# A change to a kernel

A Trainium2 kernel in raw Bass. Each change is traced through the code before it is run; then its result is given, and at the end why.

## The inputs

From the reference program:

~~~python
D_MODEL = 1024
BATCH = 1
SEQ = 1024
DEPTH = 1
DEC_BATCH = 8
DEC_SEQ = 1
PAST_LEN = 512
PAGE_SIZE = 128
BR_WIDTH = 512
N_BRANCH = 4
DN_HEADS = 4
DN_DK = 128
DN_DV = 128
DN_QKV = 2 * DN_HEADS * DN_DK + DN_HEADS * DN_DV
DN_CHUNK = 64
CONV_W = 4
LRU_WIDTH = 512
LRU_BLOCKS = 8
LRU_BW = LRU_WIDTH // LRU_BLOCKS
LRU_C = 8.0
FOX_HEADS = 4
FOX_HD = 128
Q_BLOCK = 128
FOX_F_BIAS = 3.0
MEM_TOKENS = 256
MEM_HEADS = 4
MEM_HD = 128
EPS = 1e-6
F32 = jnp.float32
IN_SIZES = (
    DN_QKV, DN_HEADS * DN_DV, DN_HEADS, DN_HEADS,
    LRU_WIDTH, LRU_WIDTH,
    FOX_HEADS * FOX_HD, FOX_HEADS * FOX_HD, FOX_HEADS * FOX_HD, FOX_HEADS, FOX_HEADS * FOX_HD,
    MEM_HEADS * MEM_HD, MEM_HEADS * MEM_HD,
    N_BRANCH * D_MODEL)
IN_OFFSETS = tuple(int(o) for o in np.cumsum(IN_SIZES)[:-1])
N_IN = int(sum(IN_SIZES))
FOX_F_OFF = int(sum(IN_SIZES[:9]))
kernel_name = 'hybrid_gdn_rglru_fox_mem_step'
~~~

The reference program's inputs, by name, type and shape:

~~~text
x_prompt: float32 [1, 1024, 1024]
x_sample: float32 [8, 1, 1024]
cache_fox_k: float32 [1, 40, 128, 4, 128]
cache_fox_v: float32 [1, 40, 128, 4, 128]
cache_fox_logf: float32 [1, 40, 128, 4]
cache_mem_k: float32 [1, 8, 256, 4, 128]
cache_mem_v: float32 [1, 8, 256, 4, 128]
state_dn: float32 [1, 8, 4, 128, 128]
state_dn_conv: float32 [1, 8, 3, 1536]
state_lru_h: float32 [1, 8, 512]
state_lru_conv: float32 [1, 8, 3, 512]
page_table: int32 [8, 4]
mem_prompt: float32 [1, 256, 1024]
norm_w: float32 [1, 1024]
w_in: float32 [1, 1024, 10252]
b_in: float32 [1, 10252]
dn_conv_w: float32 [1, 4, 1536]
dn_A_log: float32 [1, 4]
dn_dt_bias: float32 [1, 4]
dn_onorm_w: float32 [1, 128]
lru_conv_w: float32 [1, 4, 512]
lru_conv_b: float32 [1, 512]
lru_w_r: float32 [1, 8, 64, 64]
lru_b_r: float32 [1, 512]
lru_w_i: float32 [1, 8, 64, 64]
lru_b_i: float32 [1, 512]
lru_lambda: float32 [1, 512]
fox_qn_w: float32 [1, 128]
fox_kn_w: float32 [1, 128]
mem_norm_w: float32 [1, 1024]
w_mem_kv: float32 [1, 1024, 1024]
mem_qn_w: float32 [1, 128]
mem_kn_w: float32 [1, 128]
w_branch: float32 [1, 4, 512, 1024]
w_out: float32 [1, 1024, 1024]
~~~

## The kernel

This version passes the check below. Parts that the changes do not touch are left out, as marked.

~~~python
from contextlib import ExitStack, contextmanager
import concourse.bass as bass
from concourse import mybir
F32 = mybir.dt.float32
F32R = mybir.dt.float32r
I32 = mybir.dt.int32
I8 = mybir.dt.int8
ALU = mybir.AluOpType
ACT = mybir.ActivationFunctionType
AX = mybir.AxisListType
P = 128
D = 1024
KD = D // P
SEQ = 1024
NB = 8
TOK = SEQ + NB
G3 = TOK // 3
TT8 = SEQ // P
H = 4
# ... lines 20 to 23 left out
MEM = 256
# ... lines 25 to 33 left out
_o = 0
for _n, _w in (("dn_qkv", 1536), ("dn_z", 512), ("dn_b", 4), ("dn_a", 4), ("lru_x", 512), ("lru_g", 512),
               ("fq", 512), ("fk", 512), ("fv", 512), ("ff", 4), ("fg", 512), ("mq", 512), ("mg", 512),
               ("gate", 4096)):
# ... lines 38 to 41 left out
for _n, _w in (("dn_qkv", 12), ("dn_z", 4), ("lru_x", 4), ("lru_g", 4), ("fq", 4), ("fk", 4), ("fv", 4),
               ("fg", 4), ("mq", 4), ("mg", 4), ("gate", 32)):
# ... lines 44 to 48 left out
for _n, _w in (("dn_conv_w", 48), ("lru_conv_w", 16), ("lru_conv_b", 4), ("lru_b_r", 4), ("lru_b_i", 4),
               ("lru_lambda", 4), ("fox_qn_w", 1), ("mem_qn_w", 1), ("dn_onorm_w", 1), ("norm_w", 8),
               ("mem_norm_w", 8)):
# ... lines 52 to 54 left out
class Steps:
    def __init__(self, eng, sem, state):
        self.eng, self.sem, self.state = eng, sem, state
# ... lines 58 to 72 left out
    for _ in range(3):
# ... lines 74 to 88 left out
class Kernel:
    def __init__(self, nc, ins, outs, ctx):
        self.nc, self.i, self.o, self.ctx = nc, ins, outs, ctx
        sb = lambda n, s, d=F32: ctx.enter_context(nc.sbuf_tensor(n, s, d))
        sem = lambda n: ctx.enter_context(nc.semaphore(n))
        self.hH, self.hL = sb("hH", [P, KD, TOK], F32R), sb("hL", [P, KD, TOK], F32R)
        self.raw = sb("w_raw", [P, 2, KD, P])
        self.wH, self.wL = sb("wH", [P, 2, KD, P], F32R), sb("wL", [P, 2, KD, P], F32R)
        self.ident = sb("ident", [P, P])
        self.ones = sb("ones", [P, 1])
        self.bias, self.hbias = sb("bias", [P, NBROW]), sb("half_bias", [P, NBROW])
        self.par, self.hpar = sb("par", [P, NPROW]), sb("half_par", [P, NPROW])
        self.TK = sb("token_scalars", [P, TT8, 3, H])
        self.knw, self.mknw = sb("fox_kn_bc", [P, P]), sb("mem_kn_bc", [P, P])
        self.qnw, self.mqnw = sb("fox_qn_bc", [P, P]), sb("mem_qn_bc", [P, P])
        self.alpha = sb("decode_alpha_beta", [P, 2, H, NB])
        self.convs = sb("lru_states", [P, H, 32])
        self.vdec = sb("decode_values", [P, H, NB])
        self.ps = ctx.enter_context(nc.psum_tensor("ps", [P, 8, 512], F32))
        self.merged = sb("merged", [P, KD, TOK])
        self.dn_space = ExitStack()
        at = nc.sbuf_base
# ... lines 111 to 122 stand in the diff
        self.stored, self.n_stored = sem("states_stored"), 0
        self.states_stored = self.stored
        self.y_out = [sem(f"y_out{q}") for q in range(6)]
        self.stage, self.block, self.left = [], None, lambda eng: None
    def sem(self, name):
        s = self.nc.alloc_semaphore(name=name)
        self.stage.append(s)
        return s
# ... lines 131 to 150 left out
    def gate_buffer(self, name):
        at = self.nc.sbuf_base
        with self.nc.sbuf_tensor(name, [P, H, TOK], F32) as G:
# ... lines 154 to 158 left out
    def G(self, eng):
# ... lines 160 to 162 left out
    def store(self, eng, dst, src):
        eng.dma_start(dst, src).then_inc(self.stored, 16)
        self.n_stored += 16
    def plan(self, src, nk, evac, base=None):
        if base is None:
            base = 3 - self.tiles[-1][3] if self.tiles else 0
        self.tiles.append((src, nk, evac, base))
    def plan_in(self, name, n, evac="act", base=None):
        for t in range(n):
            a = OFF[name] + t * P
            self.plan(self.i["w_in"][0, :, a:a + P].rearrange("(k p) c -> p k c", p=P), KD, evac, base)
# ... lines 174 to 196 stand in the diff
        b = self.tiles[t][3]
        return self.ps[:, b:b + 3, 0:G3]
    def emptied(self, t):
        kind = self.tiles[t][2]
        n = sum(1 for x in self.tiles[:t + 1] if x[2] == kind)
        return (self.evac_act if kind == "act" else self.evac_dve), n
    def project_step(self, pe, t, xH, xL, k, groups=3, cols=G3):
        _, nk, _, b = self.tiles[t]
        if k == 0:
            pe.wait_ge(self.w_lo, t + 1)
            before = [u for u in range(t) if self.tiles[u][3] == b]
            if before:
                pe.wait_ge(*self.emptied(before[-1]))
# ... lines 210 to 222 left out
def setup(K):
# ... lines 224 to 231 left out
    with ExitStack() as c:
        sb = lambda n, s, d=F32: c.enter_context(nc.sbuf_tensor(n, s, d))
        X = sb("x_rows", [P, TT8 + 1, D])
        SQ = sb("x_square", [P, D])
# ... lines 236 to 238 left out
        ST = sb("state_rows", [24, 1536])
# ... lines 240 to 242 left out
        by_act, by_dve = (K.sem("x_scaled_" + x) for x in ("act", "dve"))
# ... lines 244 to 250 left out
        rows = lambda ap: ap.rearrange("(r p) -> r p", p=P)
# ... lines 252 to 406 left out
        K.left, K.h_ready = left, ready
# ... lines 408 to 411 left out
    def __init__(self, K, sb):
        M = self.M
        self.K = K
        self.W, self.WH, self.WL = sb("sw", [P, KD, M]), sb("swH", [P, KD, M], F32R), sb("swL", [P, KD, M], F32R)
        self.col = sb("sw_cols", [M, 8])
        self.Z = K.merged[0:M, KD - 1]
        token = lambda n: sb(n, [P, TT8 + 1, M])
        self.T, self.T1, self.U, self.S, self.S2, self.VT = (token(n) for n in (
            "s_z", "s_neg", "s_exp", "s_ratio", "s_square", "s_values"))
        self.FAC, self.PRE, self.EX = sb("s_factor", [P, M]), sb("s_before", [P, TT8, H]), sb("s_decode", [NB, M])
        self.TRI, self.ALL = sb("s_upto", [P, P]), sb("s_all", [P, P])
        self.ROWS = sb("s_rows", [TT8 * 3 * H, P])
        self.N = {x: K.sem("small_" + x) for x in
                  ("loaded", "prep", "split", "done", "z", "t1", "u", "val", "beta", "tr", "cum", "moved", "rowT",
                   "out", "rows_out")}
        self.turned = K.ps[:, self.BANK, 0:(TT8 + 1) * M].rearrange("p (t c) -> p t c", c=M)
        self.sums = K.ps[:, self.BANK, 128:128 + TT8 * 2 * H].rearrange("p (t c) -> p t c", c=2 * H)
        self.rows = K.ps[0:TT8 * 3 * H, self.BANK, 256:256 + P]
# ... lines 430 to 455 left out
        K, VT, EX, rows_out = self.K, self.VT, self.EX, self.N["rows_out"]
# ... lines 457 to 523 left out
        K, N = self.K, self.N
# ... lines 525 to 532 left out
        K, N, M = self.K, self.N, self.M
# ... lines 534 to 543 left out
        K, N = self.K, self.N
# ... lines 545 to 559 left out
def conv_tiles(K, t0, n, name, states, par, silu, OUT, tag, tail, masks=None, squares=0, small=False, side=None,
# ... lines 561 to 565 left out
    before, block = K.left, K.block
    K.stores(tag)
    XL, conv = tail.XL, tail.conv
    with ExitStack() as c:
# ... lines 570 to 572 left out
        SQ = sb("_sq", [P, 2, SEQ]) if squares else None
# ... lines 574 to 578 left out
        if True:
# ... lines 580 to 640 left out
            def _(dve):
# ... lines 642 to 646 left out
                for j in range(n + 1):
# ... lines 648 to 651 left out
                    if j < n:
# ... lines 653 to 664 left out
                        for k in range(PAD):
                            v.wait()
                            v.step(dve.scalar_tensor_tensor(y, x[:, k:k + SEQ], tap(k, j), y, ALU.mult, ALU.add))
                            ins = dve.scalar_tensor_tensor(ys, st[:, k], tap(k, j), ys, ALU.mult, ALU.add)
# ... lines 669 to 706 left out
        K.left = left
class ConvTail:
    BANK = 7
    def __init__(self, K, sb, tag, n, prompt_out, sample_out):
        self.K, self.n, self.outs = K, n, (prompt_out, sample_out)
        self.XL, self.XR = sb(tag + "_last", [P, n, CONV - 1 + NB]), sb(tag + "_last_rows", [CONV - 1 + NB, n * P])
        self.conv, self.turned, self.moved = (K.sem(tag + x) for x in ("_conv", "_last_turned", "_last_moved"))
        self.stored = K.sem(tag + "_last_stored")
    def pe(self, pe, r):
        K = self.K
# ... lines 717 to 728 left out
        K = self.K
# ... lines 730 to 733 left out
class Side:
    def left(self, eng): pass
    def sync_first(self, sp): pass
# ... lines 737 to 746 left out
    def dve_part(self, dve, j): pass
    def dve_last(self, dve): pass
# ... lines 749 to 755 stand in the diff
    with ExitStack() as c:
        sb = lambda n_, s, d=F32: c.enter_context(nc.sbuf_tensor(tag + n_, s, d))
        TH = sb("_gth", [P, TOK])
        th, silu = K.sem(tag + "_gth"), K.sem(tag + "_silu")
        out = [K.sem(f"{tag}_g_out{q}") for q in range(2)] if spill is not None else None
        if True:
            @block.sync
            def _(sp):
                def put(j):
                    sp.wait_ge(silu, j + 1)
                    sp.dma_start(spill[j], G[:, slot(j)]).then_inc(out[j % 2], 16)
                K.loads(sp, t0 + 2)
                before(sp)
                if fetch:
                    dst, src, sem = fetch
                    sp.dma_start(dst[:], src.rearrange("j p t -> p j t")).then_inc(sem, 16)
                if side:
                    side.sync_first(sp)
                for j in range(2):
# ... lines 775 to 795 stand in the diff
                for j in range(4):
                    t = t0 + j
                    if j == 0 and fresh is False:
                        before(act)
# ... lines 800 to 802 left out
                    if spill is not None and j >= 2:
                        act.wait_ge(out[j % 2], 16)
                    b = BROW[name] + j
                    act.activation(G[:, slot(j)].rearrange("p (a b) -> p a b", a=3), K.psum(t), ACT.Identity,
# ... lines 807 to 810 left out
                    act.wait_ge(*K.emptied(t))
                    if j == 0:
                        before(act)
# ... lines 814 to 819 stand in the diff
            def _(dve):
                before(dve)
                if side:
                    side.dve_first(dve)
                for j in range(4):
                    if side:
                        side.dve_part(dve, j)
# ... lines 827 to 832 stand in the diff
            def _(pe):
                for j in range(4):
# ... lines 835 to 838 left out
        def left(eng):
            eng.wait_ge(silu, 4)
# ... lines 841 to 845 left out
        K.left = left
class BranchIn:
    def __init__(self, K, tag, gate, SRC, LO, loaded=None):
        self.G, self.H = gate
        self.SRC, self.L, self.loaded = SRC, LO, loaded
        self.prod, self.hi, self.lo = K.sem(tag + "_prod"), K.sem(tag + "_br_hi"), K.sem(tag + "_br_lo")
    def dve_product(self, dve, j):
        if self.loaded is not None and j == 0:
            dve.wait_ge(self.loaded, 16)
        dve.tensor_tensor(self.SRC[:, j], self.G[:, j], self.SRC[:, j], ALU.mult).then_inc(self.prod, 1)
    def act_hi(self, act, j):
        act.wait_ge(self.prod, j + 1)
        act.activation(self.H[:, j], self.SRC[:, j], ACT.Identity).then_inc(self.hi, 1)
    def dve_lo(self, dve, j):
        dve.wait_ge(self.hi, j + 1)
        dve.tensor_tensor(self.L[:, j], self.SRC[:, j], self.H[:, j].bitcast(F32), ALU.subtract).then_inc(self.lo, 1)
# ... lines 862 to 869 stand in the diff
        self.TH = sb(f"m{n}_th", [P, self.NT, TOK])
        self.summed = K.sem(f"m{n}_summed")
        self.gate_in = [K.sem(f"m{n}_gate_in{q}") for q in range(self.NT)]
        self.branch = [t0 + len(here) + d for d in range(KD)]
        self.end = self.branch[-1] + 1
        self.away = [d for d in range(KD) if d not in here]
    def free(self, eng, d):
        if d >= self.NT:
            eng.wait_ge(*self.K.emptied(self.branch[d - self.NT]))
            if not self.first:
                eng.wait_ge(self.summed, d - self.NT + 1)
    def sync(self, sp, each=None):
        K = self.K
# ... lines 883 to 893 left out
        if self.fetch:
            dst, src, sem = self.fetch
            sp.dma_start(dst[:], src.rearrange("j p t -> p j t")).then_inc(sem, 16)
        if self.late:
            self.late.late_sync(sp)
    def pool(self, pool, upto):
        self.K.split_lo(pool, upto)
    def act(self, act, upto, each=None):
        K, t0 = self.K, self.t0
# ... lines 903 to 909 stand in the diff
            b = BROW["gate"] + KD * self.n + d
            act.activation(self.TH[:, d].rearrange("p (a b) -> p a b", a=3), K.psum(t0 + x), ACT.Tanh, scale=0.5,
                           bias=K.hbias[:, b:b + 1]).then_inc(K.evac_act, 1)
            K.split_hi(act, t0 + x + 3)
        for d in range(KD):
            K.split_hi(act, min(self.branch[d] + 2, upto))
            if self.late and d == 1:
                self.late.late_act(act)
            if self.nxt and 2 <= d < 2 + H:
                self.nxt.act_hi(act, d - 2)
            if each:
                each(act, d)
    def dve(self, dve, each=None):
        K, NT, TH = self.K, self.NT, self.TH
        self.before(dve)
# ... lines 925 to 931 stand in the diff
        for d in range(KD):
            t = self.branch[d]
            if d in self.here:
                dve.wait_ge(*K.emptied(self.t0 + self.here.index(d)))
# ... lines 936 to 938 left out
            o = K.merged[:, d] if self.first else TH[:, d % NT]
# ... lines 940 to 942 left out
            if not self.first:
                dve.wait_ge(*K.emptied(t))
                dve.tensor_tensor(K.merged[:, d], K.merged[:, d], o, ALU.add).then_inc(self.summed, 1)
# ... lines 946 to 952 left out
        K = self.K
# ... lines 954 to 960 left out
def merge_branch(K, t0, n, br, here, **how):
    nc = K.nc
    with ExitStack() as c:
        m = Merge(K, lambda n_, s: c.enter_context(nc.sbuf_tensor(n_, s, F32)), t0, n, br, here, **how)
        block = K.block
        if True:
            @block.sync
            def _(sp):
                m.sync(sp)
            @block.gpsimd
            def _(pool):
                m.pool(pool, m.end + 1)
            @block.scalar
            def _(act):
                m.act(act, m.end + 1)
            @block.vector
            def _(dve):
                m.dve(dve)
            @block.tensor
            def _(pe):
                m.pe(pe)
        def left(eng):
            eng.wait_ge(*K.emptied(m.branch[-1]))
            if not m.first:
                eng.wait_ge(m.summed, KD)
            if m.nxt:
                eng.wait_ge(m.nxt.lo, H)
            if m.fetch:
                eng.wait_ge(m.fetch[2], 16)
            if m.late:
                m.late.late_left(eng)
        K.left = left
def merge_and_output(K, t0, br, here):
    nc, i = K.nc, K.i
    HALF = D // 2
    NX = len(K.y_out)
    units = [(e, t) for e in range(2) for t in range(TT8 + 1)]
    rows_of = lambda t: P if t < TT8 else NB
    bank = lambda u: (u + 6) % 8
    with ExitStack() as c:
        sb = lambda n_, s, d=F32: c.enter_context(nc.sbuf_tensor(n_, s, d))
        m = Merge(K, sb, t0, 3, br, here)
        half = lambda x: x.rearrange("p j t -> p (j t)")[:, 0:KD * HALF].rearrange("p (k c) -> p k c", k=KD)
        WH = [sb("o_wH", [P, KD, HALF], F32R)[:], half(br.L[:])]
        at = nc.sbuf_base
# ... lines 1006 to 1010 left out
        X = m.TH[:].rearrange("p s t -> p (s t)")[:, 0:NX * HALF].rearrange("p (s c) -> p s c", s=NX)
# ... lines 1012 to 1014 left out
        if True:
            @block.sync
            def _(sp):
                def load(u):
# ... lines 1019 to 1021 left out
                    src = i["x_prompt"][0, t * P:(t + 1) * P] if t < TT8 else i["x_sample"][:, 0]
# ... lines 1023 to 1116 left out
    def __init__(self, K, sb):
        self.LO, self.UP = sb("dn_lo", [P, 7, P], I8), sb("dn_up", [P, 7, P], I8)
        self.NEGM, self.STR, self.SEL = (sb(n, [P, P]) for n in ("dn_negm", "dn_strict", "dn_last"))
        self.made, self.n = K.sem("dn_masks"), 0
# ... lines 1121 to 1146 left out
class UnitFactors(Side):
    N_SUMS = 2 * H * TT8
    def __init__(self, K, kept, c):
        nc = K.nc
        n = self.N_SUMS
        self.K = K
        self.RN, self.GC = kept
        self.rows_in = K.sem("dn_rows_in")
        tmp = lambda n_, s: c.enter_context(nc.sbuf_tensor("u" + n_, s, F32))
        self.SS, self.TM, self.RB = tmp("_ss", [P, n]), tmp("_tm", [P, n]), tmp("_rows_in", [P, 2, H, TT8])
        self.ROWS = tmp("_rows", [n, P])
        self.DS, self.DR, self.DM = (tmp(x, [NB, 2, H]) for x in ("_d_ss", "_d_rn", "_d_tm"))
        self.N = {x: K.sem("unit_" + x) for x in ("read", "rn", "tr", "moved", "out", "d_tr", "d_sq", "d_rows")}
    def sync_part(self, sp, j):
        K, N = self.K, self.N
# ... lines 1162 to 1168 left out
        K, cols = self.K, slice(ch * CH, (ch + 1) * CH)
        for q, src in enumerate((K.d_rows[ch, 0], K.d_unit[0:H, cols], K.d_unit[H:2 * H, cols])):
# ... lines 1171 to 1175 left out
    def dve_first(self, dve):
        K, N = self.K, self.N
        v = K.V(dve)
        flat = lambda x: x[:].rearrange("p r h t -> p (r h t)")
        half = self.N_SUMS // 2
# ... lines 1181 to 1191 left out
        K, N, R, DS, DR, DM = self.K, self.N, self.R, self.DS, self.DR, self.DM
# ... lines 1193 to 1202 left out
    def pe_part(self, pe, j, k):
        K, N = self.K, self.N
        if (j, k) == (1, 0):
            pe.wait_ge(N["rn"], 1)
            pe.transpose(K.ps[0:self.N_SUMS, 7, 0:P], self.RB[:].rearrange("p r h t -> p (r h t)"), K.ident[:]
                         ).then_inc(N["tr"], 1)
# ... lines 1209 to 1214 left out
    def act_before(self, act, j):
        K, N = self.K, self.N
        if j == 1:
            act.wait_ge(N["tr"], 1)
# ... lines 1219 to 1222 left out
class DeltaOut:
    def __init__(self, K, sb):
        self.GATE, self.KN = sb("d_gate", [P, 2, TOK]), sb("d_kn", [P, H, P])
        self.spilled = [K.sem(f"dn_gate_out{q}") for q in range(2)]
        self.n = [0, 0]
    def sync_end(self, sp):
        for q in range(2):
# ... lines 1230 to 1236 stand in the diff
        self.GZ = tmp("_z_slots", [P, 2, TOK])
        self.X = tmp("_x", [P, 2, D])
        self.MH, self.ML = (c.enter_context(K.nc.sbuf_tensor(x, [P, KD, MEM], F32R)) for x in ("memH", "memL"))
        self.KV = tmp("_kv", [P, 2 * H, MEM])
        self.SQ = self.KV[:, 0:H].rearrange("p h m -> p (h m)")
# ... lines 1242 to 1247 stand in the diff
            sp.dma_start(self.X[:, t], self.K.i["mem_prompt"][0, t * P:(t + 1) * P]).then_inc(self.Y["in"], 16)
    def act_before(self, act, j):
        super().act_before(act, j)
        Y = self.Y
        if j == 0:
            act.wait_ge(Y["in"], 32)
            for t in range(2):
                act.activation(self.SQ, self.X[:, t], ACT.Square, accum_out=self.M[0][:, t:t + 1]
                               ).then_inc(Y["sq"], 1)
                act.wait_ge(Y["sq"], t + 1)
        if j == 2:
            for k in range(KD):
                act.wait_ge(Y["tr"], k + 1)
                act.activation(self.MH[:, k], self.K.ps[:, 6 + k % 2, 0:MEM], ACT.Identity, scale=self.w(k)
                               ).then_inc(Y["hi"], 1)
# ... lines 1263 to 1266 left out
    def left(self, eng):
        eng.wait_ge(self.N["out"], 32)
        eng.wait_ge(self.Y["lo"], KD)
        eng.wait_ge(self.tail.stored, 32)
    def dve_part(self, dve, j):
        super().dve_part(dve, j)
        K, Y = self.K, self.Y
# ... lines 1274 to 1282 left out
        if j == 2:
            for k in range(KD):
                dve.wait_ge(Y["hi"], k + 1)
                dve.scalar_tensor_tensor(self.ML[:, k], K.ps[:, 6 + k % 2, 0:MEM], self.w(k),
                                         self.MH[:, k].bitcast(F32), ALU.mult, ALU.subtract).then_inc(Y["lo"], 1)
    def pe_part(self, pe, j, k):
        super().pe_part(pe, j, k)
        if (j, k) == (3, 5):
            pe.wait_ge(self.Y["lo"], KD)
# ... lines 1292 to 1294 left out
        if k == 0:
            pe.wait_ge(self.N["d_rows"], 2)
            pe.wait_ge(self.Y["scaled"], 2)
        if k >= 2:
            pe.wait_ge(self.Y["lo"], k - 1)
# ... lines 1300 to 1302 left out
        last.then_inc(self.Y["tr"], 1)
def delta_rule(K, masks, units, out, t0, t_kv):
# ... lines 1305 to 1307 left out
    LO, UP, NEGM, STR = masks.LO, masks.UP, masks.NEGM, masks.STR
    with ExitStack() as c:
        sb = lambda n_, s, d=F32: c.enter_context(nc.sbuf_tensor("d" + n_, s, d))
        one = lambda n_: sb(n_, [P, H, P])
        two = lambda n_: sb(n_, [P, 2, H, P])
        X, Y, ST, DT, W, M1, U, STG, O, SQ = (one(n_) for n_ in (
            "_x", "_y", "_state", "_dT", "_w", "_m1", "_u", "_st_decayed", "_o", "_osq"))
        NU, QKT, QG, VB, KBG, KD_ = (two(n_) for n_ in ("_nu", "_qkT", "_qgT", "_vb", "_kbg", "_kdec"))
        RN, GC = units.RN, units.GC
        GATE, KN, spilled = out.GATE, out.KN, out.spilled
        SC, GE, GL = sb("_sc", [P, 3, NCH, H]), sb("_ge", [P, NCH, H]), sb("_g_end", [P, NCH, H])
        OS, OR, OM = sb("_os", [P, H]), sb("_or", [P, H]), sb("_om", [P, H])
        kT = lambda ch, h: K.merged[:, h, ch * CH:(ch + 1) * CH]
        vT = lambda ch, h: K.merged[:, H + h, ch * CH:(ch + 1) * CH]
        qT = lambda ch: K.OT[:, :, ch * CH:(ch + 1) * CH]
        S = {n_: K.sem("dn_" + n_) for n_ in
             ("gl", "gld", "sc", "diff", "decay", "w", "unit", "qk", "qg", "gram", "nu", "tok", "kn", "vb",
              "kb", "turned", "first", "m1", "m1e", "yT", "dxy", "upx", "upy", "wT", "wTe", "u", "ue", "o", "ocp", "on",
# ... lines 1326 to 1334 left out
        early, block = K.left, K.block
        class FirstChunk(Side):
            def late_pe(self, pe, j, k): pass
            def late_act(self, act, j):
                if j == 3:
                    act.wait_ge(S["diff"], 1)
                    act.activation(DT[:], DT[:], ACT.Exp).then_inc(S["decay"], 1)
# ... lines 1342 to 1345 left out
        project_tiles(K, t_kv, 8, None, units.KV, "mk", x=(units.MH, units.ML), cols=MEM, by_dve=True,
                      fresh=(units.N["out"], 32), first=(units.Y["lo"], KD), late=FirstChunk(),
                      stores=[(K.emptied(t_kv + e), K.d_mkv[e], units.KV[:, e]) for e in range(8)])
        before = K.left
        K.stores("dn")
        state_stored = K.stored
        if True:
            @block.sync
            def _(sp):
                def rows(ch):
# ... lines 1356 to 1383 left out
                    pool.tensor_copy(Y[:], mb(K.ident[:])).then_inc(S["first"], 1)
# ... lines 1385 to 1708 left out
        def left(eng):
            eng.wait_ge(*K.emptied(END - 1))
            eng.wait_ge(S["on"], NCH)
            eng.wait_ge(S["fine"], 1)
# ... lines 1713 to 1719 stand in the diff
        sb = lambda n_, s, d=F32: kept.enter_context(nc.sbuf_tensor("e" + n_, s, d))
        big = lambda n_, s: c.enter_context(nc.sbuf_tensor("e" + n_, s, F32))
        S4 = [P, NB, H, P]
        self.SK, self.UU, self.O = sb("_sk", [P, NB, H]), sb("_u", [P, NB, H]), sb("_o", [P, NB, H])
        self.OR, self.OQ = sb("_or", [32, P]), sb("_oq", [32, P])
        self.OS, self.OR1, self.OM = sb("_os", [32, 1]), sb("_or1", [32, 1]), sb("_om", [32, 1])
        self.SD, self.ROW = big("_state", S4), big("_row", S4)
        self.T, self.ADD = big("_prod", [P, H, P]), big("_add", [P, H, P])
        self.s_in = [K.sem(f"de_state_in{b}") for b in range(NB)]
        self.k_in = [K.sem(f"de_k_in{x}") for x in range(2)]
        self.q_in = [K.sem(f"de_q_in{x}") for x in range(2)]
        self.N = {x: K.sem("de_" + x) for x in ("s_read", "u", "k_used", "new", "o", "oT", "osq", "on", "ob")}
    def load_rows(self, sp, r, x, sem):
        n = NB // 2
# ... lines 1734 to 1741 stand in the diff
                         ).then_inc(self.s_in[b], 16)
    def sync_part(self, sp, x):
        sp.wait_ge(self.N["k_used"], NB // 2 * (x + 1))
# ... lines 1745 to 1750 left out
        K, N, SD, ADD, UU = self.K, self.N, self.SD, self.ADD, self.UU
# ... lines 1752 to 1764 left out
        K, N, SK, UU, T, SD = self.K, self.N, self.SK, self.UU, self.T, self.SD
# ... lines 1766 to 1788 left out
        K, N = self.K, self.N
# ... lines 1790 to 1797 left out
        K, N = self.K, self.N
# ... lines 1799 to 1807 left out
        K, N = self.K, self.N
# ... lines 1809 to 1815 left out
class Lru(Side):
    def __init__(self, K, c, tail, kept):
        nc = K.nc
        self.K, self.tail = K, tail
        self.HS, self.HR = kept
        sb = lambda n_, s, d=F32: c.enter_context(nc.sbuf_tensor("l" + n_, s, d))
        self.BD = sb("_blocks", [P, 2, H, P])
        self.A, self.U = sb("_a", [P, H, TOK]), sb("_u", [P, H, TOK])
        self.SM = sb("_sp", [P, 6, H])
        self.h_stored = K.sem("lru_h_stored")
        self.N = {x: K.sem("lru_" + x) for x in ("zero", "w_in", "product", "gate", "nla", "a", "th", "u", "root",
                                                 "h", "hT", "hTe", "lam", "lamu")}
        self.lam = K.par[:, PROW["lru_lambda"]:PROW["lru_lambda"] + H]
# ... lines 1829 to 1831 left out
        K = self.K
# ... lines 1833 to 1845 left out
        K = self.K
# ... lines 1847 to 1850 left out
        K, N = self.K, self.N
# ... lines 1852 to 1866 left out
        K, N = self.K, self.N
# ... lines 1868 to 1875 left out
        K, N = self.K, self.N
# ... lines 1877 to 1898 left out
        K, N = self.K, self.N
# ... lines 1900 to 1909 left out
    def dve_part(self, dve, j):
        K, N, A, U = self.K, self.N, self.A, self.U
# ... lines 1912 to 1931 left out
class RowTurns:
    BANK = 6
    def __init__(self, K, tag):
        self.K, self.tag = K, tag
        self.turned, self.moved = K.sem(tag + "_turned"), K.sem(tag + "_turn_moved")
        self.normed = K.sem(tag + "_normed")
        self.turns = []
        self.norm = None
# ... lines 1940 to 1946 left out
    def pe(self, pe, turn):
        K = self.K
        _, kind, src, dst, n, m = turn
# ... lines 1950 to 1959 left out
    def act(self, act, turn):
        K = self.K
        _, kind, src, dst, n, m = turn
# ... lines 1963 to 1965 left out
        else:
            act.activation(dst[0], heads(K.ps[:, self.BANK])[:, :, 0:n], ACT.Identity, scale=dst[1]
# ... lines 1968 to 1974 stand in the diff
    of = lambda tile: turns.of(tile) if turns else []
    before, block = K.left, K.block
    K.stores(tag)
    with ExitStack() as c:
        sb = lambda n_, s, d=F32: c.enter_context(nc.sbuf_tensor(tag + n_, s, d))
        if RQ is not None:
            SQ = sb("_sq", [P, 2, SEQ])
            QS, QM = sb("_qss", [P, H, TT8]), sb("_qtm", [P, H, TT8])
            sq, sums = K.sem(tag + "_qsq"), K.sem(tag + "_qsum")
        if rows is not None:
            row_list, sizes, norm, after = rows
# ... lines 1986 to 1998 left out
        if True:
            @block.sync
            def _(sp):
                for dst, src, sem in early:
                    sp.dma_start(dst, src).then_inc(sem, 16)
                if side:
# ... lines 2005 to 2013 stand in the diff
                    side.sync_last(sp)
                if settle:
                    settle(sp)
                for (sem, count), dst, src in stores:
                    sp.wait_ge(sem, count)
                    K.store(sp, dst, src)
            @block.gpsimd
            def _(pool):
                if side:
                    for j in range(n):
                        K.split_lo(pool, t0 + j + 2)
                        if j == 0:
                            before(pool)
                        side.pool_part(pool, j)
                if not by_dve:
                    K.split_lo(pool, end + 1 if preload else end)
            @block.scalar
            def _(act):
# ... lines 2032 to 2038 stand in the diff
                    if late:
# ... lines 2040 to 2045 stand in the diff
                    else:
                        act.activation(DST[:, j].rearrange("p (a b) -> p a b", a=3), K.psum(t), ACT.Identity,
                                       bias=K.bias[:, row + j:row + j + 1]).then_inc(K.evac_act, 1)
                    if RQ is not None:
                        act.wait_ge(*K.emptied(t))
                        if j >= 2:
                            act.wait_ge(sums, j - 1)
                        act.activation(SQ[:, j % 2], DST[:, j, 0:SEQ], ACT.Square).then_inc(sq, 1)
# ... lines 2054 to 2056 left out
            def _(pe):
                if first:
                    pe.wait_ge(*first)
                for j in range(n):
                    todo = of(j)
                    def meanwhile(k, j=j, todo=todo):
                        if j == 0 and k == 0:
                            if ready:
                                pe.wait_ge(*ready)
# ... lines 2066 to 2122 left out
        K.left = left
        if RQ is not None:
            K.last_norms = lambda pe, x, of: norms(pe, n - 1, range(x * TT8 // of, (x + 1) * TT8 // of))
class GateBulk:
    def __init__(self, K, sb, tag, t0, n, slots):
        self.K, self.t0, self.n, self.slots = K, t0, n, slots
        self.GATE = sb("_gate", [P, slots, TOK])
        self.spilled = [K.sem(f"{tag}_gate_out{q}") for q in range(slots)]
    def act(self, act, t):
        K, j, q = self.K, t - self.t0, (t - self.t0) % self.slots
# ... lines 2133 to 2141 left out
        K, q = self.K, (t - self.t0) % self.slots
# ... lines 2143 to 2147 left out
class SiluBulk:
    def __init__(self, K, sb, tag, t0, name, G):
        self.K, self.t0, self.name, self.G = K, t0, name, G
        self.TH = sb("_gth", [P, TOK])
        self.th, self.silu = K.sem(tag + "_gth"), K.sem(tag + "_silu")
    def act(self, act, t):
        K, G, j = self.K, self.G, t - self.t0
# ... lines 2155 to 2169 left out
def attend(K, KT, V, RQ, Q, tag, fox, t0, nt, new_bulk):
# ... lines 2171 to 2175 left out
    UB = 4 if fox else MEM // P
    units = [(n, b, min(UB, nb[n] - b)) for n in range(len(its)) for b in range(0, nb[n], UB)]
# ... lines 2178 to 2180 left out
    W = SEQ if fox else MEM
# ... lines 2182 to 2204 left out
        N = {x: K.sem(tag + "_" + x) for x in ("rel", "s", "lg", "max", "exp", "rs", "pT",
                                               "pTe", "v", "od", "b", "oe")}
# ... lines 2207 to 2231 left out
        before, block, last_norms = K.left, K.block, K.last_norms
# ... lines 2233 to 2607 left out
        K.left = left
def build(nc, ins, outs):
    with ExitStack() as ctx:
        K = Kernel(nc, ins, outs, ctx)
        dram = lambda name, shape: nc.dram_tensor(name, shape, F32).ap()
        K.d_rows = dram("rows_g_c_beta", (TT8, 3, H, P))
        K.d_ab = dram("decode_alpha_beta_rows", (2, H, NB))
        K.d_lf = dram("decode_logf", (NB, H))
        K.d_qk = dram("decode_qk", (2, NB, H, P))
        K.d_unit = dram("unit_factors_q_k", (2 * H, SEQ))
        K.d_q = dram("decode_q", (NB, H, P))
        K.d_mkv = dram("mem_kv_spill", (2 * H, P, MEM))
        K.d_z = dram("z_gate_spill", (H, P, TOK))
        K.d_gate = dram("gate_spill", (4, KD, P, TOK))
        at = {}
        here = [[], [0, 1], [0], [0]]
        apart = [(n, d) for d in range(KD) for n in range(4) if d not in here[n]]
        with_delta, with_fox = apart[0:18], apart[18:28]
        K.gate_of = {}
# ... lines 2627 to 2642 left out
        at["mem_kv"] = len(K.tiles)
# ... lines 2644 to 2663 left out
        sizes = [P] * TT8 + [NB]
        cols = lambda j: slice(j * P, j * P + sizes[j])
        rows_of = lambda p, s: [outs[p][0, 0, t * P:(t + 1) * P] for t in range(TT8)] + [outs[s][0, :, 0]]
        in_stack = lambda c: (lambda n_, s, d=F32: c.enter_context(nc.sbuf_tensor(n_, s, d)))
        KX = K.merged[:, H:2 * H]
        fox, kept, values, ends, memory = (ExitStack() for _ in range(5))
        with K.joined():
            setup(K)
            with ExitStack() as c:
                sb = in_stack(c)
                masks = DeltaMasks(K, sb)
                held = sb("u_rn", [P, 2, H, TT8]), sb("u_gc", [P, 3, H, P])
                with ExitStack() as c2:
                    tail = ConvTail(K, in_stack(c2), "ca", 12, "dn_conv", "dn_conv_s")
# ... lines 2678 to 2684 stand in the diff
                delta_rule(K, masks, units, out, at["delta"], at["mem_kv"])
            K.dn_space.close()
            VR = fox.enter_context(nc.sbuf_tensor("fox_v_rows", [P, TT8, H, P], F32))
            RQ = fox.enter_context(nc.sbuf_tensor("fox_rq", [P, H, TT8], F32))
            C = fox.enter_context(nc.sbuf_tensor("fox_c_bc", [P, SEQ], F32))
            PG = fox.enter_context(nc.sbuf_tensor("fox_pages", [1, NB * PAGES], I32))
            with ExitStack() as c:
                decode = DeltaDecode(K, kept, c)
                project_tiles(K, at["fk"], 4, BROW["fk"], KX, "fk", side=decode, settle=out.sync_end)
            VX = values.enter_context(nc.sbuf_tensor("fox_vT", [P, H, TOK], F32))
            VS = values.enter_context(nc.sbuf_tensor("fox_v_new_rows", [NB, H, P], F32))
            with nc.sbuf_tensor("fox_k_new_rows", [NB, H, P], F32) as KS:
                KR = K.merged[:, 0:H].rearrange("p h t -> p (h t)")[:, 0:SEQ * H].rearrange(
                    "p (t h d) -> p t h d", t=TT8, h=H)
                k_rows = [KR[:, j] for j in range(TT8)] + [KS[:]]
                turns = RowTurns(K, "fkr")
                after = [turns.out(j // 5, KX[:, :, cols(j)], k_rows[j], n) for j, n in enumerate(sizes)]
                w = K.par[:, PROW["fox_qn_w"]:PROW["fox_qn_w"] + 1]
# ... lines 2703 to 2709 stand in the diff
            v_rows = [VR[:, j] for j in range(TT8)] + [VS[:]]
            turns = RowTurns(K, "fvr")
            after = [turns.out(j // 3, VX[:, :, cols(j)], v_rows[j], n) for j, n in enumerate(sizes)]
            c_in, pg_in = K.sem("fox_c_in"), K.sem("fox_pages_in")
            project_tiles(K, at["fq"], 4, BROW["fq"], K.merged, "fq", turns=turns, RQ=RQ,
                          early=[(C[:].rearrange("p (t d) -> p t d", d=P),
# ... lines 2716 to 2720 left out
            kept.close()
            attend(K, KX, VR, RQ, lambda h, t: K.merged[:, 0:H][:, h, t], "fa", (C, PG, c_in, pg_in, (turns.moved, len(turns.turns))), at["with_fox"], len(with_fox),
                   lambda sb: GateBulk(K, sb, "fa", at["with_fox"], len(with_fox), 1))
            fox.close()
            with K.gate_buffer("z_gate") as GA:
# ... lines 2726 to 2735 stand in the diff
                      for n_, s in (("lru_h_cols", [P, H, 9]), ("lru_h_rows", [9, BW]))]
            with ExitStack() as c:
                tail = ConvTail(K, in_stack(c), "cb", 4, "lru_conv", "lru_conv_s")
                lru = Lru(K, c, tail, h_kept)
                conv_tiles(K, at["lru_x"], 4, "lru_conv_w", K.convs, K.par, False, lambda j: K.OT[:, j], "cb",
                           tail, side=lru)
                lru.A2 = c.enter_context(nc.sbuf_tensor("l_a_squared", [P, TOK], F32))
                gate_branch(K, at["lru_g"], "lru_g", G[0], "gb", lru, fresh=True)
            KV = memory.enter_context(nc.sbuf_tensor("mem_kv_in", [P, 2 * H, MEM], F32))
            merge_branch(K, at["merge1"], 1, BranchIn(K, "m1", G, K.OT, K.OT_r), here[1],
                         fetch=(KV, K.d_mkv, K.sem("mem_kv_in")), late=lru)
        with K.joined():
            sb = in_stack(memory)
            KX, VX = KV[:, 0:H], KV[:, H:2 * H]
            KR, VR = sb("mem_k_rows", [P, 2, H, P]), sb("mem_v_rows", [P, 2, H, P])
# ... lines 2751 to 2753 left out
            after = [turns.out(0, KX[:, :, cols(j)], KR[:, j], P) for j in range(2)]
# ... lines 2755 to 2759 left out
            project_tiles(K, at["mq"], 4, BROW["mq"], K.OT, "mq", turns=turns, RQ=RQ,
                          rows=([KR[:, j] for j in range(2)], [P, P], K.mknw, after),
# ... lines 2762 to 2780 left out
def kernel(**inputs):
# ... lines 2782 to 2786 left out
    for name in INS:
        a = np.ascontiguousarray(inputs[name])
        arrays["in_" + name] = a
        ins[name] = nc.dram_tensor("in_" + name, a.shape, mybir.dt.from_np(a.dtype), kind="ExternalInput").ap()
    for name, shape in OUTS:
        outs[name] = nc.dram_tensor("out_" + name, shape, F32, kind="ExternalOutput").ap()
# ... lines 2793 to 2795 left out
~~~

## The check

Each version is built for the chip and then run in the instruction-level simulator with its race detector on. The run must end, and the outputs must be finite and agree with the reference within bounds. A version can fail by a data race, a semaphore race, a deadlock, NaN or inf, wrong values, a read of memory that it has not written, or a refusal by the build. The simulator fills memory that was never written with NaN and refuses most reads of bytes that still belong to an earlier tile.

## Change 1, to the kernel above

~~~diff
--- before.py
+++ after.py
@@ -111,12 +111,13 @@
         self.OT = sb("branch_in", [P, H, TOK])
         self.OT_r = self.rounded("branch_in_r", at)
         self.dn_convs = self.dn_space.enter_context(nc.sbuf_tensor("dn_conv_states", [P, 12, 24], F32))
-        self.w_loaded = [sem("w_loaded0"), sem("w_loaded1")]
+        self.w_loaded = [sem(f"w_loaded{q}") for q in range(4)]
         self.w_hi, self.w_lo = sem("w_hi"), sem("w_lo")
         self.tile_done = sem("tile_done")
         self.evac_act, self.evac_dve = sem("evac_act"), sem("evac_dve")
         self.tiles = []
         self.at_load = self.at_hi = self.at_lo = 0
+        self.raw_of, self.raw_free = {}, {}
         self.v_sem, self.v_n = sem("vector_step"), [0]
         self.a_sem, self.a_n = sem("scalar_step"), [0]
         self.p_sem, self.p_n = sem("pool_step"), [0]
@@ -174,23 +175,35 @@
     def loads(self, sp, upto):
         for t in range(self.at_load, min(upto, len(self.tiles))):
             src, nk = self.tiles[t][0:2]
-            if t >= 2:
-                sp.wait_ge(self.w_lo, t - 1)
-            sp.dma_start(self.raw[:, t % 2, 0:nk], src).then_inc(self.w_loaded[t % 2], 16)
+            q, n, last = self.raw_use(t)
+            if t in self.raw_free:
+                sp.wait_ge(*self.raw_free[t])
+            if last is not None:
+                sp.wait_ge(self.w_lo, last + 1)
+            sp.dma_start(self.raw_at(t)[:, 0:nk], src).then_inc(self.w_loaded[q], 16)
             self.at_load = t + 1
+    def raw_slot(self, t):
+        return self.raw_of[t][0] if t in self.raw_of else t % 2
+    def raw_at(self, t):
+        return self.raw_of[t][1] if t in self.raw_of else self.raw[:, t % 2]
+    def raw_use(self, t):
+        q = self.raw_slot(t)
+        users = [u for u in range(t) if self.raw_slot(u) == q]
+        return q, len(users), users[-1] if users else None
     def split_hi(self, act, upto):
         for t in range(self.at_hi, min(upto, len(self.tiles))):
             nk = self.tiles[t][1]
-            act.wait_ge(self.w_loaded[t % 2], 16 * (t // 2 + 1))
+            q, n, _ = self.raw_use(t)
+            act.wait_ge(self.w_loaded[q], 16 * (n + 1))
             if t >= 2:
                 act.wait_ge(self.tile_done, t - 1)
-            act.activation(self.wH[:, t % 2, 0:nk], self.raw[:, t % 2, 0:nk], ACT.Identity).then_inc(self.w_hi, 1)
+            act.activation(self.wH[:, t % 2, 0:nk], self.raw_at(t)[:, 0:nk], ACT.Identity).then_inc(self.w_hi, 1)
             self.at_hi = t + 1
     def split_lo(self, pool, upto):
         for t in range(self.at_lo, min(upto, len(self.tiles))):
             nk = self.tiles[t][1]
             pool.wait_ge(self.w_hi, t + 1)
-            pool.tensor_tensor(self.wL[:, t % 2, 0:nk], self.raw[:, t % 2, 0:nk],
+            pool.tensor_tensor(self.wL[:, t % 2, 0:nk], self.raw_at(t)[:, 0:nk],
                                self.wH[:, t % 2, 0:nk].bitcast(F32), ALU.subtract).then_inc(self.w_lo, 1)
             self.at_lo = t + 1
     def psum(self, t):
@@ -749,7 +762,7 @@
     def pe_part(self, pe, j, k): pass
     def pe_last(self, pe): pass
 def gate_branch(K, t0, name, G, tag, side=None, spill=None, fetch=None, fresh=False,
-                next_by_dve=False):
+                next_by_dve=False, then=None):
     nc = K.nc
     before, block = K.left, K.block
     slot = (lambda j: j % 2) if spill is not None else (lambda j: j)
@@ -775,21 +788,22 @@
                     K.loads(sp, t0 + 3 + j)
                     if side:
                         side.sync_part(sp, j)
+                K.loads(sp, t0 + 4 + 2)
                 if spill is not None:
                     put(0)
                     put(1)
                 if side:
                     side.sync_last(sp)
-                K.loads(sp, t0 + 4 + 2)
                 if spill is not None:
+                    K.loads(sp, t0 + 4 + 4)
                     put(2)
-                    K.loads(sp, t0 + 4 + 3)
+                    K.loads(sp, t0 + 4 + 5)
                     put(3)
                 if side:
                     side.sync_stores(sp)
             @block.gpsimd
             def _(pool):
-                K.split_lo(pool, t0 + 4 + (2 if next_by_dve else 1))
+                K.split_lo(pool, t0 + 4 + 1)
             @block.scalar
             def _(act):
                 K.split_hi(act, t0 + 2)
@@ -814,6 +828,8 @@
                     if j >= 1:
                         act.wait_ge(silu, j)
                     act.activation(TH[:], G[:, slot(j)], ACT.Tanh).then_inc(th, 1)
+                    if then and j >= 1:
+                        then.act_hi(act, j - 1)
                 if side:
                     side.act_last(act)
             @block.vector
@@ -827,6 +843,9 @@
                     dve.wait_ge(th, j + 1)
                     g = G[:, slot(j)]
                     dve.scalar_tensor_tensor(g, TH[:], 1.0, g, ALU.add, ALU.mult).then_inc(silu, 1)
+                    if then:
+                        dve.wait_ge(silu, j + 1)
+                        then.dve_product(dve, j)
                 if side:
                     side.dve_last(dve)
             @block.tensor
@@ -862,8 +881,8 @@
 class Merge:
     NT = 3
     def __init__(self, K, sb, t0, n, br, here, first=False, prepared=False, nxt=None, fetch=None,
-                 late=None):
-        self.late = late
+                 late=None, begun=False):
+        self.late, self.begun = late, begun
         self.K, self.t0, self.n, self.br, self.here = K, t0, n, br, here
         self.first, self.prepared, self.nxt, self.fetch = first, prepared, nxt, fetch
         self.before = K.left
@@ -903,7 +922,7 @@
         K.split_hi(act, t0 + 2)
         self.before(act)
         if not self.prepared:
-            for j in range(H):
+            for j in range(H - 1 if self.begun else 0, H):
                 self.br.act_hi(act, j)
         for x, d in enumerate(self.here):
             act.wait_ge(K.tile_done, t0 + x + 1)
@@ -925,7 +944,7 @@
         for j in range(H + 1):
             if self.prepared:
                 break
-            if j < H:
+            if j < H and not self.begun:
                 self.br.dve_product(dve, j)
             if j:
                 self.br.dve_lo(dve, j - 1)
@@ -1230,7 +1249,7 @@
             sp.wait_ge(self.spilled[q], 16 * self.n[q])
         sp.wait_ge(self.state_stored, 16)
 class UnitsAndMemory(UnitFactors):
-    def __init__(self, K, kept, c, tail):
+    def __init__(self, K, kept, c, tail, t_kv):
         super().__init__(K, kept, c)
         self.tail = tail
         tmp = lambda n_, s: c.enter_context(K.nc.sbuf_tensor("y" + n_, s, F32))
@@ -1242,6 +1261,10 @@
         self.R = self.KV[0:NB, H:2 * H].rearrange("b h m -> b (h m)").rearrange("b (r h d) -> b r h d", r=2, h=H)
         self.M = [tmp(x, [P, 2]) for x in ("_ss", "_rs", "_tm")]
         self.Y = {x: K.sem("mem_" + x) for x in ("in", "sq", "scaled", "tr", "hi", "lo")}
+        for x, q in ((2, 2), (3, 3), (6, 2), (7, 3)):
+            K.raw_of[t_kv + x] = (q, self.X[:, q - 2].rearrange("p (k c) -> p k c", k=KD))
+            if x < 4:
+                K.raw_free[t_kv + x] = (self.Y["tr"], KD)
         self.w = lambda k: K.par[:, PROW["mem_norm_w"] + k:PROW["mem_norm_w"] + k + 1]
     def sync_first(self, sp):
         for t in range(2):
@@ -1713,7 +1736,7 @@
         K.left = left
         out.state_stored = state_stored
 class DeltaDecode(Side):
-    POOL_AT = ((0, 1, 2), (3, 4, 5), (6, 7), ())
+    POOL_AT = ((0,), (1, 2), (3, 4, 5), (6, 7))
     def __init__(self, K, kept, c):
         nc = K.nc
         self.K = K
@@ -1734,8 +1757,8 @@
         src = self.K.d_qk[r, n * x:n * (x + 1)].rearrange("b h d -> (b h d)").unsqueeze(0)
         sp.dma_start(self.ROW[:, n * x:n * (x + 1)].rearrange("p b h d -> p (b h d)"),
                      src.broadcast_to([P, n * H * P])).then_inc(sem, 16)
-    def sync_first(self, sp):
-        for b in range(NB):
+    def sync_first(self, sp, half):
+        for b in range(NB // 2 * half, NB // 2 * (half + 1)):
             if b % (NB // 2) == 0:
                 self.load_rows(sp, 1, b // (NB // 2), self.k_in[b // (NB // 2)])
             sp.dma_start(self.SD[:, b], self.K.i["state_dn"][0, b].rearrange("h v k -> v h k")
@@ -1968,7 +1991,7 @@
                            ).then_inc(self.moved, 1)
 def project_tiles(K, t0, n, row, DST, tag, x=None, cols=TOK, turns=None, rows=None, stores=(), RQ=None,
                   preload=True, side=None, late=None, ready=None, first=None, settle=None,
-                  fresh=None, early=(), by_dve=False):
+                  fresh=None, early=(), by_dve=False, turned_first=False):
     nc = K.nc
     xH, xL = x or (K.hH, K.hL)
     end = t0 + n
@@ -2005,9 +2028,11 @@
                     K.loads(sp, t0 + 2)
                     before(sp)
                     K.loads(sp, t0 + 3)
-                    side.sync_first(sp)
+                    side.sync_first(sp, 0)
+                    K.loads(sp, t0 + 4)
+                    side.sync_first(sp, 1)
                     for j in range(2):
-                        K.loads(sp, t0 + 4 + j)
+                        K.loads(sp, t0 + 5 + j)
                         side.sync_part(sp, j)
                 K.loads(sp, end + 2 if preload else end)
                 if side:
@@ -2032,7 +2057,9 @@
                 for j in range(n):
                     t = t0 + j
                     K.split_hi(act, t + 2 if preload else min(t + 2, end))
-                    if j == 0 and fresh is None:
+                    if j == 0 and turned_first:
+                        act.wait_ge(*ready)
+                    elif j == 0 and fresh is None:
                         before(act)
                     if j == 0 and fresh is not None:
                         act.wait_ge(*fresh)
@@ -2040,6 +2067,8 @@
                         late.late_act(act, j)
                     for turn in of(j):
                         turns.act(act, turn)
+                    if j == 0 and turned_first:
+                        before(act)
                     act.wait_ge(K.tile_done, t + 1)
                     if row is None:
                         act.activation(DST[:, j], K.ps[:, K.tiles[t][3], 0:cols], ACT.Identity).then_inc(K.evac_act, 1)
@@ -2678,7 +2707,7 @@
                     conv_tiles(K, at["dn_qkv"], 12, "dn_conv_w", K.dn_convs, K.hpar, True,
                                lambda j: K.OT[:, j] if j < H else K.merged[:, j - H], "ca", tail,
                                masks=masks, squares=2 * H, small=True, ready=K.h_ready)
-                    units = UnitsAndMemory(K, held, c2, tail)
+                    units = UnitsAndMemory(K, held, c2, tail, at["mem_kv"])
                     KV = units.KV
                     gate_branch(K, at["dn_z"], "dn_z", units.GZ, "ga", units, spill=K.d_z, next_by_dve=True)
                 out = DeltaOut(K, sb)
@@ -2703,7 +2732,7 @@
                 for j, n in enumerate(sizes):
                     turns.back(2 + j // 5, k_rows[j], KX[:, :, cols(j)], n, w, j + 1)
                 project_tiles(K, at["fv"], 4, BROW["fv"], VX, "fv", turns=turns,
-                              rows=(k_rows, sizes, K.knw, after), late=decode, ready=K.emptied(at["fv"] - 1),
+                              rows=(k_rows, sizes, K.knw, after), late=decode, ready=K.emptied(at["fv"] - 1), turned_first=True,
                               stores=[((turns.normed, j + 1), d, k_rows[j])
                                       for j, d in enumerate(rows_of("fox_k", "fox_k_s"))])
         with K.joined():
@@ -2726,10 +2755,11 @@
                 z_in = K.sem("z_in")
                 in_a = BranchIn(K, "m0", GA, K.OT, K.OT_r, loaded=z_in)
                 with K.gate_buffer("c_gate") as G:
-                    gate_branch(K, at["fg"], "fg", G[0], "gc", fetch=(GA[0], K.d_z, z_in))
+                    in_c = BranchIn(K, "m2", G, K.merged, None)
+                    gate_branch(K, at["fg"], "fg", G[0], "gc", fetch=(GA[0], K.d_z, z_in), then=in_c)
                     with nc.sbuf_tensor("c_low", [P, H, TOK], F32R) as LO:
-                        merge_branch(K, at["merge2"], 2, BranchIn(K, "m2", G, K.merged, LO), here[2], first=True,
-                                     nxt=in_a)
+                        in_c.L = LO
+                        merge_branch(K, at["merge2"], 2, in_c, here[2], first=True, nxt=in_a, begun=True)
                 merge_branch(K, at["merge0"], 0, in_a, here[0], prepared=True)
             G = ends.enter_context(K.gate_buffer("b_m_gate"))
             h_kept = [ends.enter_context(nc.sbuf_tensor(n_, s, F32))
~~~

### Trace

1. Hunks in order.
 - `w_loaded` grows to four semaphores, and `raw_of` and `raw_free` appear.
 - `loads` and `split_hi` take their slot from `raw_use`, and they and `split_lo` take their address from `raw_at`.
 - `gate_branch` gains `then`. Its SP loads move ahead of the puts, two more loads join the spill path, and the pool splits one tile fewer.
 - After each silu, DVE runs `dve_product(j)` and ACT runs `act_hi(j-1)`.
 - `Merge` gains `begun`, which skips products and the first three `act_hi`.
 - `UnitsAndMemory` maps mk tiles 2, 3, 6, 7 onto its `X`, with tiles 2 and 3 gated by `Y["tr"]`.
 - `DeltaDecode.POOL_AT` is respread and `sync_first` is halved.
 - `project_tiles` gains `turned_first`, used by "fv".
 - Branch 2 builds `in_c` early, and `L` is set later.

2. Slot counts. Without an entry in `raw_of`, slot = t % 2. With mk0 at an even t, mk0, mk4 use slot 0, mk1, mk5 slot 1, mk2, mk6 slot 2, mk3, mk7 slot 3. For mk6, `raw_use` gives n = 1 and last = mk2, so SP waits `w_lo` ≥ mk2+1 and ACT waits `w_loaded[2]` ≥ 32. For mk2, n = 0, and `raw_free` asks `Y["tr"]` ≥ 8. mk4 waits for the low split of mk0, its own slot's last user. Does a later tile miscount, since mk2 and mk3 left slots 0 and 1? `users` is counted by actual slot, so the 16·(n+1) totals agree. The entries exist before gate "ga" issues its loads, because `units` is built first.

3. SP order in "ga". `loads(t0+6)` now precedes put(0). Its last tile, t0+5, waits for the low split of t0+3, hence for `tile_done` ≥ t0+2. ACT waits for put(0) only at j = 2. Could ACT hold the high split of t0+3 until after that wait? Its place in the loop is in left-out lines, so this possible cycle is neither shown nor excluded. Then mk2 and mk3 wait `Y["tr"]` ≥ 8; ACT's j = 2 part also needs those transposes, and put(2) needs silu 3, which comes later. No printed wait makes the transposes depend on put(2).

4. Handover of the low split. The pool stops at mk0 and mk1 passes to the `by_dve` consumer. Both increment `w_lo`. The DVE lines of `project_tiles` are left out, so whether a wait separates the two increments is unseen.

5. `then=in_c`. At j = 0 DVE makes silu 1, waits for it and multiplies into `K.merged[:, 0]`. At j = 1 ACT waits silu 1, writes TH, then `act_hi(0)` waits prod 1. At j = 3 ACT does `act_hi(2)`, leaving `act_hi(3)` for `range(H - 1, H)` in the merge. DVE's prod 4 is the last. `hi` reaches 4 in total, and `dve_lo(j-1)` waits for each. `H[:, j]` is written only after prod j+1, the end of the gate's reads. `in_c.L = LO` runs before the first `dve_lo` is emitted. This closes.

6. "fk" and "fv". `sync_first(sp, 0)` covers b = 0..3 with k half 0, and `(sp, 1)` covers 4..7 with half 1, so every load is still issued. The tile load between them waits only on `w_lo`. For "fv", `turned_first` makes ACT wait for `ready`, the last "fk" tile emptied, does the j = 0 turns, then runs `before`. The bodies of those turns are partly left out; no fault is shown.

7. Lifetime of the new raw slots. `units` is allocated on `c2`, and `out = DeltaOut(K, sb)` stands at the indentation of `with ExitStack() as c2`, so `c2` is closed before `delta_rule` runs. But `project_tiles(K, t_kv, 8, ...)` runs inside `delta_rule`, after that function allocates its own buffers. What lies over `units.X`?

8. Bytes per partition from the base of `c2`, with space reused as a stack.
 - Tail: `XL` 12·11·4 = 528, `XR` 1536·4 = 6144.
 - Factors: `SS`, `TM`, `RB` 256 each, `ROWS` 512, three of 32. This totals 8048.
 - `GZ` 2·1032·4 = 8256, to 16304. `X` 8192: slot 2 is 16304–20400, slot 3 is 20400–24496. `MH` starts at 24496.

 After `c2` closes:
 - `GATE` 8256 and `KN` 2048, to 10304.
 - In `delta_rule`, 2048 each: `_x` 10304, `_y` 12352, `_state` 14400, `_dT` 16448–18496, `_w` 18496, `_m1` 20544, `_u` 22592.

 `DT` therefore lies wholly in slot 2. Alignment padding of tens of bytes does not separate them.

9. Are these live together? `FirstChunk.late_act` has, at j = 3, `act.wait_ge(S["diff"], 1)` and `act.activation(DT[:], DT[:], ACT.Exp)`, inside the mk projection. So `DT` is filled before ACT handles mk3's result. SP loads mk6 into slot 2 once `w_lo` ≥ mk2+1, with no wait on `diff`, `decay` or any reader of `DT`; mk6 is absent from `raw_free`. ACT and the low splitter must then read those bytes as weights. Previously `units.X` was dead here and only `self.raw` received weights.

10. Trip by hand. mk2 is in slot 2 when the projection begins. After its low split, SP writes 4096 bytes per partition for mk6. If that precedes the making of `DT`, the `diff` writer or the Exp spoils mk6's weights. If it follows, the DMA spoils the decay that chunk 0 needs. Could an order through `w_lo` save it? It orders SP only after the split of mk2. The Exp at j = 3 waits on `diff`, and nothing printed orders that Exp with mk6's DMA. mk6's split must also come after ACT's j = 3 work: `split_hi(act, t + 2)` reaches mk6 only at j = 5. The live ranges overlap on every schedule. The Trainium skill, in its overview of the architecture, says engines are independent and synchronise only by semaphores, with unsynchronised access to the same memory a real hazard.

11. Weighing. The handover in step 4 and the load order in step 3 stay possible faults resting on unseen lines. The overlap of mk6's raw slot with `DT` follows from printed allocations and is unguarded. Wrong values would follow too, but the race detector should report the unordered SP DMA and ACT/`diff` accesses first. The forecast is a data race.

Verdict before the run: it fails with a data race (chance of passing: 13 in 100).

### Result

The version failed with a data race.

~~~text
RaceCondition: Single-core race (core 0)
WRITE(d_state) without proper synchronization with prior op READ(y_x) which is DVE instruction #260, but this WRITE is only synchronized with DVE instructions through #258.
Prior Instruction I-2951 : DVE TensorTensor wait:S[w_hi]>=19 out=[dt.float32r@wL_set:[[2048, 128], [1, 1024]]] in=[dt.float32@y_x_set:[[2048, 128], [1, 1024]], dt.float32@wH_set:[[2048, 128], [1, 1024]]] op=AluOpType.subtract  update:S[w_lo]++1
Current Instruction I-3074 :  PL Memset wait:S[ga_g_out1]>=32 out=[dt.float32@d_state_set:[[512, 128], [1, 512]]] mode=Const constant=0  update:S[dn_zero]++1
~~~

## Trying a fix

Steps 7 and 8 found the overlap. `w_hi` 19 marks tile 18, mk2; its DVE split reads `y_x`, and Pool's memset writes `d_state` (14400–16448) past slot 2's start, 16304. `X` must move beneath late-written `GATE`; borrowing conv's equal-sized `SQ` keeps the layout size.

~~~diff
--- before.py
+++ after.py
@@ -584,5 +584,5 @@
         XI = sb("_in", [P, 2, PAD + TOK])
         TH = sb("_th", [P, 2, TOK]) if silu else None
-        SQ = sb("_sq", [P, 2, SEQ]) if squares else None
+        SQ = tail.SQ if squares else None
         padded, th, fin = (K.sem(tag + x) for x in ("_padded", "_tanh", "_silu"))
         sq, sums = K.sem(tag + "_sq"), K.sem(tag + "_sums")
@@ -1255,5 +1255,5 @@
         tmp = lambda n_, s: c.enter_context(K.nc.sbuf_tensor("y" + n_, s, F32))
         self.GZ = tmp("_z_slots", [P, 2, TOK])
-        self.X = tmp("_x", [P, 2, D])
+        self.X = tail.SQ
         self.MH, self.ML = (c.enter_context(K.nc.sbuf_tensor(x, [P, KD, MEM], F32R)) for x in ("memH", "memL"))
         self.KV = tmp("_kv", [P, 2 * H, MEM])
@@ -1367,4 +1367,7 @@
             def late_left(self, eng):
                 eng.wait_ge(S["unit"], 1)
+        @block.vector
+        def _(dve):
+            early(dve)
         project_tiles(K, t_kv, 8, None, units.KV, "mk", x=(units.MH, units.ML), cols=MEM, by_dve=True,
                       fresh=(units.N["out"], 32), first=(units.Y["lo"], KD), late=FirstChunk(),
@@ -2704,5 +2707,7 @@
                 held = sb("u_rn", [P, 2, H, TT8]), sb("u_gc", [P, 3, H, P])
                 with ExitStack() as c2:
+                    shared = in_stack(c2)("y_x", [P, 2, D])
                     tail = ConvTail(K, in_stack(c2), "ca", 12, "dn_conv", "dn_conv_s")
+                    tail.SQ = shared
                     conv_tiles(K, at["dn_qkv"], 12, "dn_conv_w", K.dn_convs, K.hpar, True,
                                lambda j: K.OT[:, j] if j < H else K.merged[:, j - H], "ca", tail,
~~~

`X` becomes 0–8192, wholly beneath `GATE`, likely first written after the mk tiles. `MH` stays at 24496 and no bytes are added. `GZ` now lies under `DT`; `early(dve)` makes DVE wait for the spills, and put(3) follows SP's `w_lo` wait for mk0, which also orders the handover. Left-out writers, another early buffer user, or conv's exit missing a read of `SQ` remain risks. Chance of passing: 66 in 100.

The patched version passed the check.

The run confirms that `X` at 0–8192 removes the fault; the patched version was not run on a chip. `early(dve)`, not tested alone, may order more than needed and gives up DVE's overlap with the "ga" spills; it and the late use of `GATE` rest on left-out lines. "`X` must move" is too strong for the reported pair, which a Pool wait for mk2's split could order; that wait would not order mk6's load against `_state` or `DT`.

## Why change 1 failed

Bytes that still hold weights may be given to another buffer only if its writes are ordered after the weights' last read. The rule comes from the shared addresses. Before the change `X` was no weight slot: weights had `self.raw`, and `left` in `UnitsAndMemory` waits `Y["lo"]`, which follows the last use of `X`.

A chip could be harmed: the Trainium skill, in its overview of the architecture, says engines synchronise only through semaphores. A memset between the load and the split would zero at most 36 weights per partition, while a load that lands after the memset would spoil the zero state.

The trace in hindsight. Steps 7 and 8 decided it. Recounting gives the same 8048, 16304, 24496 and 10304.

Step 11 is false: "should report the unordered SP DMA and ACT/`diff` accesses first". The run reported a Pool memset against a DVE split. Step 8 had `_state` at 14400 but did not compare its end with 16304.

That `DT` and mk6's slot share bytes with no printed wait between them, as steps 9 and 10 say, is sound but was not what the run reported; the repair separates these too. Step 10's "The live ranges overlap on every schedule" goes further than the printed lines show: the readers of `DT` are left out.

Steps 3 and 4 rested on left-out lines. The load order of step 3 stands in the patched version, and the run ended. For step 4 the pass proves less, since `early(dve)` adds a wait ahead of DVE's part in the mk projection; the failing run, however, reported nothing about the handover before it stopped.

To carry over. When a change makes a scratch buffer hold data past the close of its stack, compare both ends of every later buffer placed there, and check what each writer, an initial memset included, waits for.
